# A change to a kernel

A Trainium2 kernel in raw Bass. Each change is traced through the code before it is run; then its result is given, and at the end why.

## The inputs

From the reference program:

~~~python
D_MODEL = 1024
BATCH = 1
SEQ = 256
DEPTH = 1
CHUNK = 64
EPS = 1e-6
ROPE_THETA = 10000.0
A_HEADS = 8
A_DK = 64
A_DV = 64
CONV_K = 4
B_HEADS = 8
B_KV_HEADS = 2
B_HD = 64
IDX_HEADS = 8
IDX_HD = 64
TOPK_MAX = 256
N_GROUPS = 4
EXPERTS_PER_GROUP = 4
N_EXPERTS = N_GROUPS * EXPERTS_PER_GROUP
TOPK_IN_GROUP = 2
D_EXPERT = 256
A_QK_W = A_HEADS * A_DK
A_V_W = A_HEADS * A_DV
B_Q_W = B_HEADS * B_HD
B_KV_W = B_KV_HEADS * B_HD
CONV_W = 2 * A_QK_W + A_V_W
IN_SPLITS = (
    ("a_q", A_QK_W), ("a_k", A_QK_W), ("a_v", A_V_W), ("a_z", A_V_W),
    ("a_beta", A_HEADS), ("a_alpha", A_HEADS),
    ("b_q", B_Q_W), ("b_k", B_KV_W), ("b_v", B_KV_W),
    ("i_q", IDX_HEADS * IDX_HD), ("i_k", IDX_HD), ("i_w", IDX_HEADS),
    ("gate_a", D_MODEL), ("gate_b", D_MODEL),
)
D_IN = sum(n for _, n in IN_SPLITS)
PLE_DIM = 256
HG_HEADS = 4
HG_DK = 128
HG_DV = 128
HG_KW = HG_HEADS * HG_DK
HG_VW = HG_HEADS * HG_DV
HG_CHUNK = 64
FOX_HEADS = 8
FOX_DH = 64
FOX_BLOCK = 128
def setup_inputs(seed=0):
    out = dict(first_inputs(seed))
    for name, value in second_inputs(seed + 1).items():
        if name != "x":
            out[name + "_2"] = value
    return out
def setup_inputs(seed=0):
    import zlib
    import numpy as np
    out = dict(_drawn_inputs(seed))
    spreads = {}
    factors = {'b_gate': 7.952,
     'a_norm_g': 3.815,
     'norm2_g': 2.89,
     'b_router_expert': 4.98,
     'norm_mix_g_2': 5.257,
     'hg_lb_logits_2': 8.0,
     'hg_onorm_g_2': 8.0,
     'fox_q_norm_g_2': 8.0,
     'fox_k_norm_g_2': 8.0,
     'norm_ffn_g_2': 15.409,
     'norm_ple_g_2': 200.0,
     'w_ple_gate_2': 23.808,
     'p_2': 8.0,
     'w_ple_proj_2': 8.0}
    for name, (base, spread) in spreads.items():
        noise = np.random.default_rng([zlib.crc32(name.encode()), seed]).standard_normal(out[name].shape)
        drawn = base * np.exp(spread * noise) if base else spread * noise
        out[name] = jnp.asarray(drawn.astype(out[name].dtype))
    for name, factor in factors.items():
        out[name] = (out[name] * factor).astype(out[name].dtype)
    return out
~~~

## The kernel

This version passes the check below. Parts that the changes do not touch are left out, as marked.

~~~python
from contextlib import ExitStack
import concourse.bass as bass
from concourse import mybir
F32 = mybir.dt.float32
F32R = mybir.dt.float32r
BF16 = mybir.dt.bfloat16
I32 = mybir.dt.int32
ALU = mybir.AluOpType
ACT = mybir.ActivationFunctionType
X = mybir.AxisListType.X
P = 128
S = 256
NT = S // P
# ... lines 14 to 22 left out
Z_Z, Z_BETA, Z_ALPHA, Z_BQ, Z_BV, Z_IQ, Z_IW, TOK_W = 0, 512, 520, 528, 1168, 1296, 1872, 1880
# ... lines 24 to 26 left out
HEADS, HD = 8, 64
# ... lines 28 to 31 left out
N_EXP = N_GROUPS * PER_GROUP
# ... lines 33 to 50 left out
def two_block_program(nc, x, positions, norm1_g, w_in, b_gate, conv_w, a_log, dt_bias, a_norm_g,
# ... lines 52 to 58 left out
    with ctx:
        def sb(name, shape, dt=F32):
            return ctx.enter_context(nc.sbuf_tensor(name, shape, dt))
        def sem(name):
            return ctx.enter_context(nc.semaphore(name))
# ... lines 64 to 124 left out
        raw = sb("raw", [P, RAW, CH])
        w_hi = sb("w_hi", [P, SPL, CH], F32R)
        w_lo = sb("w_lo", [P, SPL, CH], F32R)
        x_tok = sb("x_tok", [P, NT, DM])
        h_hi = sb("h_hi", [P, KD, S], F32R)
        h_lo = sb("h_lo", [P, KD, S], F32R)
        o_hi = sb("o_hi", [P, 8, S], F32R)
        o_lo = sb("o_lo", [P, 8, S], F32R)
        rt_hi = sb("rt_hi", [P, KD, 28], F32R)
        rt_lo = sb("rt_lo", [P, KD, 28], F32R)
        rt_raw = sb("rt_raw", [P, KD, 28])
        ident = sb("ident", [P, P])
        upto = sb("upto", [P, P])
        after = sb("after", [P, P])
        ones = sb("ones", [P, P])
        ident_bf = sb("ident_bf", [P, P], BF16)
        future_bf = sb("future_bf", [P, P], BF16)
        lvl = sb("lvl", [P, len(LEVELS), P])
        rows = sb("rows", [R_ALL, P])
        chan = sb("chan", [P, R_ALL])
        rep = sb("rep", [P, C_ALL])
        pos_i = sb("pos_i", [P, NT], I32)
        pos_f = sb("pos_f", [P, NT])
        cs = sb("cs", [P, 2, NT, 32])
# ... lines 149 to 154 stand in the diff
        ps = ctx.enter_context(nc.psum_tensor("ps", [P, 8 * 512], F32))
        def bank(b, n=1):
            return ps[:, 512 * b:512 * (b + n)]
        def view(off, *shape, of=arena):
            n = 1
            for s in shape:
                n *= s
            v = of[:, off:off + n]
            if len(shape) == 2:
                v = v.rearrange("p (a b) -> p a b", a=shape[0])
            if len(shape) == 3:
                v = v.rearrange("p (a b c) -> p a b c", a=shape[0], b=shape[1])
            if len(shape) == 4:
                v = v.rearrange("p (a b c d) -> p a b c d", a=shape[0], b=shape[1], c=shape[2])
            return v
        def by_row(x):
            return x.rearrange("p t (j k) -> p t k j", k=KD)
        def mid(ap, n):
            return ap.unsqueeze(1).broadcast_to([ap.shape[0], n, ap.shape[1]])
        def last(ap, n):
            return ap.unsqueeze(len(ap.shape)).broadcast_to(list(ap.shape) + [n])
        def split3(ap, a):
            return ap.rearrange("p (a b) -> p a b", a=a)
# ... lines 178 to 183 left out
        z_t = view(3760, 12, S + 3)
        y_t = view(6868, 12, S)
        qkv = view(9940, NT, CONV_W)
        q_t, k_t, kb_t = ([view(first + 512 * n, 2, S) for first in (14036, 19924)] for n in range(3))
        v_b, k_b, kb_g, k_dec = (view(first, NT, 512) for first in (3760, 4784, 5808, 7892))
        gate = view(6868, 16, S)
        q_dec, q_dec_t = view(13012, NT, 512), view(17108, NT, 4, P)
        g_mask, dec, a_t, qk_t = (view(first, NT, HEADS, CHUNK) for first in (10964, 11988, 13012, 18900))
        lev = view(10964, NT, HEADS, CHUNK), view(9940, NT, HEADS, CHUNK)
        inv, inv_t, prod = (view(14036 + 1024 * n, NT, HEADS, CHUNK) for n in range(3))
# ... lines 194 to 202 left out
        ro_t = view(15060, 11, S)
        score, work = view(3760, NT, S), view(4272, NT, S)
        prob = view(10964, NT, HEADS, S)
        rel = view(10964, NT, HEADS, S)
        prob_t = view(15060, 24, P)
        ga, gb = [view(18448 + 1024 * c, 4, S) for c in range(2)], (view(5808, 4, S), view(8208, 4, S))
        act_s2, act_p2 = (view(4096 + 1024 * n, 2, NT, D_EXP) for n in range(2))
        place = view(6144, NT, S)
        x_cols = view(18448, KD, S)
        xs_hi, xs_lo = (view(8192 + 2048 * n, KD, S, of=arena_rounded) for n in range(2))
        y_hi, y_lo = (view(12288 + 2048 * n, 2, DM, of=arena_rounded) for n in range(2))
        place_t = view(16384, 2, S, of=arena_rounded)
        count = view(20500, S)
        act_s = view(4096, 2, 2, S)
        act_p = view(5120, 2, 2, S)
        xg = view(8600, NT, DM)
        cols_t = view(20000, S)
        root_rep, root_diag = view(20700, S), view(20956, NT, P)
        z2 = view(0, NT, TOK_W2)
        hq, hk, hb, hd, he = (view(5136 + 1024 * n, 8, P) for n in range(5))
        hx = view(10256, 2, 8, P)
        hsc = view(12304, 8, P)
        hqb, hkd, hkd_t, hs0 = (view(10256 + 512 * n, 4, P) for n in range(4))
        ho, hsq = view(9232, NT, 512), view(8208, NT, 512)
# ... lines 227 to 233 stand in the diff
        res = view(4096, NT, DM)
        nrm2 = split3(small[:, 472:504], 2)
        ssg4, ssg = split3(small[:, 512:516], 2), small[:, 516:518]
        rms4, rstd4 = small[:, 518:522], small[:, 522:526]
        ssq4 = split3(small[:, 506:510], 2)
        primed = small[:, 510:511]
        ssq, rms, rstd = small[:, 0:2], small[:, 2:4], small[:, 4:6]
        sp1, sp2, sp3 = split3(small[:, 16:32], 2), split3(small[:, 32:48], 2), split3(small[:, 48:64], 2)
        beta, glog = split3(small[:, 64:80], 2), split3(small[:, 80:96], 2)
        e_g, e_gl = split3(small[:, 96:112], 2), split3(small[:, 112:128], 2)
        nrm = split3(small[:, 128:160], 2)
        fade = split3(small[:, 160:168], 2)
        mx, nmx, den, rden = (split3(small[:, 160 + 16 * n:176 + 16 * n], 2) for n in range(4))
        top8 = small[:, 224:232]
        iw = split3(small[:, 232:248], 2)
        rl = split3(small[:, 248:288], 2)
        ga1, ga2 = split3(small[:, 288:296], 2), split3(small[:, 296:304], 2)
        gs1, gs2, gs3 = small[:, 304:306], small[:, 306:308], small[:, 308:310]
        el, e1h, e2h, ea = (split3(small[:, 312 + 8 * n:320 + 8 * n], 2) for n in range(4))
        tie, group4 = small[:, 344:348], small[:, 404:408]
        seq = small[:, 348:352]
        scal, slot_scal = split3(small[:, 96:130], 2), split3(small[:, 130:164], 2)
        key4, ord4, start4, order_f = (small[:, 164 + 4 * n:168 + 4 * n] for n in range(4))
        in_group, slot2 = split3(small[:, 180:188], 2), small[:, 188:190]
        cmp16, sel16 = split3(small[:, 192:208], 4), split3(small[:, 208:224], 4)
        tok_pos = split3(small[:, 224:232], 2)
        comb = split3(small[:, 352:384], 2)
        lb, lbc, lbt = small[:, 384:388], small[:, 388:392], small[:, 392:396]
        alog = small[:, 396:404]
        sp4 = split3(small[:, 408:424], 2)
        ttmp = split4(small[:, 424:456], 2, 4)
# ... lines 265 to 270 stand in the diff
        w_high, w_ready, w_used = sem("w_high"), sem("w_ready"), sem("w_used")
        s_x1 = sem("x_second_tile_loaded")
        s_first_row = sem("first_norm_gains_loaded")
        s_x, s_rows, s_rep, s_pos, s_rt = sem("x_loaded"), sem("rows_loaded"), sem("rep_loaded"), sem("pos_loaded"), sem("router_loaded")
        s_p = sem("p_loaded")
        s_pool, s_const = sem("pool_step"), sem("constants_ready")
        s_act, s_dve = sem("act_step"), sem("dve_step")
        s_chan_ps, s_chan = sem("setup_vectors_in_psum"), sem("channel_vectors_ready")
        s_rt_hi, s_rt_lo = sem("router_high"), sem("router_split")
        s_sq, s_ms, s_rt_n, s_xn, s_xt, s_hhi, s_h = (sem(n) for n in (
            "squares_summed", "mean_square", "root", "x_normed", "x_transposed", "h_high", "h_ready"))
        (s_conv_ev, s_tap, s_conv, s_silu_y, s_tok_ev, s_yt, s_qkv, s_beta, s_spe,
         s_spx, s_spm, s_glog, s_gsum, s_eg, s_l2s, s_l2r, s_qn, s_heads_ps, s_heads,
         s_gmask, s_dps, s_dexp, s_kkqk, s_at, s_inv0, s_inv0_ps, s_inv0_ev, s_lev,          s_prod_ps, s_prod, s_dinv, s_inv, s_wt_ps, s_wt, s_v_ps, s_v, s_st_ps, s_st,
         s_o_ps, s_o, s_ors, s_orr, s_zs, s_on, s_ot_ps, s_ohi, s_o_ready) = (sem(n) for n in (
# ... lines 286 to 296 left out
        (s_trig, s_sin, s_roped, s_ro_ps, s_ro, s_rel_ps, s_rel, s_log_ps, s_msk, s_nmx, s_exp,
         s_prob, s_pt_ps, s_pt, s_pv_ps, s_pv_hi, s_bout) = (sem(n) for n in (
# ... lines 299 to 302 left out
        s_dinvd, s_invd = sem("correction_of_inverse_in_psum"), sem("inverse_rows_updated")
        s_x_half = sem("x_half_ready")
        s_xg = sem("x_times_gain_ready")
        s_down_half, s_diag, s_rrep_ps, s_rrep = (sem(n) for n in (
            "first_half_of_down_in_psum", "root_diagonal_ready", "root_rows_in_psum", "root_rows_ready"))
        s_scaled, s_gate_sc, s_ple_half = (sem(n) for n in (
# ... lines 309 to 311 left out
        (s_gate, s_merge, s_merge_hi, s_merged,
         s_small_ps, s_rlm, s_rle, s_comb, s_silu, s_prod2,
         s_ahi, s_a, ) = (sem(n) for n in (
# ... lines 315 to 318 left out
        (s_sp_ps, s_sp_act, s_turned, s_y_hi, s_group, s_place, s_xs, s_sl, s_order, s_y) = (sem(n) for n in (
# ... lines 320 to 324 left out
        (s_hev, s_lbe, s_lbs, s_fg, s_logf, s_hd, s_he, s_hx, s_hsc_ps, s_hsc,
         s_hkd, s_hg_ps, s_hg_ev) = (sem(n) for n in (
            "hg_in_sbuf", "lb_shifted", "lb_exps", "forget_ready", "log_forget_ready",
            "level_distance", "level_decay", "level_operand", "level_scores_in_psum",
            "level_scores_taken", "edge_operands",
            "hg_kd_state_and_out_in_psum", "hg_kd_state_and_out_ready"))
        s_ga = sem('first_branch_gated')
# ... lines 332 to 339 stand in the diff
            return c // 2, slice(CHUNK * (c % 2), CHUNK * (c % 2) + CHUNK)
        def by_keys(j):
            if j < 2:
                return 0, slice(j, 8, 2)
            h0 = (j - 2) % 2 + 4 * ((j - 2) // 2)
            return 1, slice(h0, h0 + 3, 2)
        def heads_of(j):
# ... lines 347 to 354 left out
        def _(sp):
# ... lines 356 to 399 left out
            for c in range(2):
                for t in range(NT):
                    cols = slice(512 * c, 512 * c + 512)
                    sp.wait_ge(s_result, 2 * c + t + 1)
                    sp.dma_start(out[0][P * t:P * t + P, cols], res[:, t, cols]).then_inc(s_out, 16)
            sp.wait_ge(s_out, 64)
        @block.gpsimd
        def _(pool):
            n_pool = [0]
            def step(ins):
                n_pool[0] += 1
                ins.then_inc(s_pool, 1)
                pool.wait_ge(s_pool, n_pool[0])
# ... lines 413 to 415 left out
            pool.memset(ones[:, :], 1.0).then_inc(s_const, 1)
            pool.wait_ge(s_const, 2)
            pool.tensor_copy(ident_bf[:, :], ident[:, :]).then_inc(s_const, 1)
# ... lines 419 to 438 left out
            for c in range(2):
# ... lines 440 to 442 left out
                pool.tensor_copy(ident_c[rows_c], ident[rows_c, rows_c]).then_inc(s_const, 1)
# ... lines 444 to 453 left out
            for c in range(8):
                pool.wait_ge(s_gate_ev2, c + 1)
                g = gate2[:, 2 * c:2 * c + 2, :]
                pool.tensor_tensor(g, g, mid(root_rep, 2), ALU.mult).then_inc(s_gate_sc, 1)
        @block.scalar
        def _(act):
            n_act, split_at = [0], [0]
            def step(ins):
                n_act[0] += 1
                ins.then_inc(s_act, 1)
                act.wait_ge(s_act, n_act[0])
            def ahead(i, end=N_CH):
                while split_at[0] < min(i + SPL, end):
# ... lines 467 to 471 left out
                    act.activation(w_hi[:, j % SPL, 0:kt * n], raw[:, j % RAW, 0:kt * n],
                                   ACT.Copy).then_inc(w_high, 1)
# ... lines 474 to 481 left out
            def first_norm():
                act.wait_ge(s_const, 2)
                act.activation(primed, ones[:, 0:1], ACT.Sqrt)
                for t in range(NT):
# ... lines 486 to 489 left out
                    act.activation(rms[:, t:t + 1], rms[:, t:t + 1], ACT.Sqrt).then_inc(s_rt_n, 1)
# ... lines 491 to 501 left out
            def norm(n, turn, row, between=lambda: None):
# ... lines 503 to 510 left out
                act.activation(rms, rms, ACT.Sqrt).then_inc(s_rt_n, 1)
            def final_and_mix():
# ... lines 513 to 525 left out
                act.activation(rms4, rms4, ACT.Sqrt).then_inc(s_rt_n, 2)
# ... lines 527 to 535 left out
            for c in range(6):
                ahead(CONV[c])
                act.wait_ge(w_used, CONV[c] + 1)
                act.activation(z_t[:, 2 * c:2 * c + 2, 3:S + 3], split3(bank(conv_bank(c)), 2),
                               ACT.Copy).then_inc(s_conv_ev, 1)
# ... lines 541 to 544 left out
            act.activation(rt_hi[:, :, :], rt_raw[:, :, :], ACT.Copy).then_inc(s_rt_hi, 1)
            def tok_in(b):
                act.wait_ge(w_used, TOK[b][1] + 1)
                act.activation(z_tok[:, :, TOK_BLK * b:TOK_BLK * (b + 1)],
                               split3(bank(4 + 2 * (b % 2), 2), 2)[:, :, 0:TOK_BLK],
                               ACT.Copy).then_inc(s_tok_ev, 1)
# ... lines 551 to 555 left out
            def gate_out(G, c, dst, ev):
                act.wait_ge(w_used, G[c] + 1)
                act.activation(dst[:, 2 * c:2 * c + 2, :], split3(bank(6 + c % 2), 2),
                               ACT.Copy).then_inc(ev, 1)
# ... lines 560 to 575 left out
            for j in range(6):
                act.wait_ge(s_yt, j + 1)
                t, g = j // 3, j % 3
                act.activation(qkv[:, t, 512 * g:512 * g + 512], bank(j % 4), ACT.Copy).then_inc(s_qkv, 1)
            ahead(TOK[1][1])
            act.wait_ge(s_l2s, 1)
            act.activation(nrm, nrm, ACT.Sqrt).then_inc(s_l2r, 1)
# ... lines 583 to 588 left out
            act.activation(small[:, 384:392], small[:, 384:392], ACT.Exp).then_inc(s_lbe, 1)
# ... lines 590 to 595 left out
            act.activation(small[:, 96:128], bank(2)[:, 0:32], ACT.Exp).then_inc(s_eg, 1)
# ... lines 597 to 603 left out
            def turned(dst, n, first_bank, sig, done):
                for j in range(n):
                    act.wait_ge(sig, j + 1)
                    act.activation(dst(j), bank(first_bank(j)), ACT.Copy).then_inc(done, 1)
# ... lines 608 to 619 left out
            for t in range(NT):
                act.wait_ge(s_inv0_ps, t + 1)
                act.activation(inv[:, t].rearrange("p a b -> p (a b)"), bank(t), ACT.Copy).then_inc(s_inv0_ev, 1)
            for n in range(1, len(C_LEVELS)):
                for t in range(NT):
# ... lines 625 to 627 left out
                    act.activation(prod[:, t].rearrange("p a b -> p (a b)"), bank(t), ACT.Copy).then_inc(s_prod, 1)
            gate_out(GATE, 1, gate, s_gate_ev)
            def new_values_in(c):
                t, rows_c = at_chunk(c)
                act.wait_ge(s_v_ps, c + 1)
                act.activation(v_new[rows_c, t, :], bank((0, 5, 6, 5)[c])[rows_c, :], ACT.Copy).then_inc(s_v, 1)
            def delta_out_in(c):
                t, rows_c = at_chunk(c)
                act.wait_ge(s_o_ps, c + 1)
                act.activation(o_tok[rows_c, t, :], bank((1, 2, 3, 1)[c])[rows_c, :], ACT.Copy).then_inc(s_o, 1)
# ... lines 638 to 646 left out
            def out_high(n, first_bank):
                for b in range(2):
                    act.wait_ge(s_ot_ps, 2 * n + b + 1)
                    act.activation(o_hi[:, 2 * b:2 * b + 2, :], split3(bank(first_bank + b), 2),
                                   ACT.Copy).then_inc(s_ohi, 1)
            for j in range(6):
                act.wait_ge(s_ro_ps, j + 1)
                n = 2 if j < 5 else 1
                act.activation(ro_t[:, 2 * j:2 * j + n, :], split3(bank(j), 2)[:, 0:n, :],
                               ACT.Copy).then_inc(s_ro, 1)
            gate_out(GATE, 2, gate, s_gate_ev)
            act.wait_ge(s_ors, 1)
            act.activation(nrm[:, :, 0:8], nrm[:, :, 0:8], ACT.Sqrt).then_inc(s_orr, 1)
# ... lines 660 to 679 left out
            def prob_tiles(dst, base):
                for j in range(6):
                    act.wait_ge(s_pt_ps, base + j + 1)
                    act.activation(dst[:, 4 * j:4 * j + 4, :].rearrange("p a b -> p (a b)"),
                                   bank(j % 4), ACT.Copy).then_inc(s_pt, 1)
            def attention_high(base):
                for b in range(2):
                    act.wait_ge(s_pv_ps, base + b + 1)
                    act.activation(o_hi[:, 4 + 2 * b:6 + 2 * b, :], split3(bank(2 + b), 2),
                                   ACT.Copy).then_inc(s_pv_hi, 1)
# ... lines 690 to 695 left out
            def merge_high(PR, first):
                for c in range(2):
                    ahead(PR[1][c])
                    act.wait_ge(s_merge, first + c + 1)
                    act.activation(h_hi[:, 4 * c:4 * c + 4, :], ga[c], ACT.Copy).then_inc(s_merge_hi, 1)
# ... lines 701 to 704 left out
            def ffn(F, first):
                for e in range(len(F)):
# ... lines 707 to 710 left out
                    act.wait_ge(s_prod2, first + e + 1)
                    b = 2 * (e % 2)
                    act.activation(o_hi[:, b:b + 2, :], act_p[:, e % 2], ACT.Copy).then_inc(s_ahi, 1)
# ... lines 714 to 732 left out
            def act_high_of(s):
                act.wait_ge(s_turned, s + 1)
                b, n = 2 * (s % 2), P * len(WINDOWS[s // PER_GROUP])
                act.activation(o_hi[:, b:b + 2, 0:n], split3(bank(TURN_BANKS[s]), 2)[:, :, 0:n],
                               ACT.Copy).then_inc(s_ahi, 1)
            def slots_out_high(w, c):
                act.activation(y_hi[:, w, 512 * c:512 * c + 512], bank(2 * w + c), ACT.Copy).then_inc(s_y_hi, 1)
            def sparse_experts():
                for s in range(N_EXP):
# ... lines 742 to 744 left out
                    if s == 0:
                        act.wait_ge(s_sp_ps, PS_PLACE_T)
                        act.activation(place_t, split3(bank(2), 2), ACT.Copy).then_inc(s_sp_act, 1)
# ... lines 748 to 769 left out
            act.activation(primed, ones[:, 0:1], ACT.Sqrt)
# ... lines 771 to 773 left out
            act.activation(rms, rms, ACT.Sqrt).then_inc(s_rt_n, 1)
            def cols_to_sbuf(b, n, count):
                act.wait_ge(s_cols_ps, count)
                act.activation(cols_t[0:n, :], bank(b)[0:n, 256:512], ACT.Copy).then_inc(s_cols, 1)
# ... lines 778 to 791 left out
            def tok_out(b):
                act.wait_ge(w_used, TOK2[b][1] + 1)
                act.activation(z2[:, 0, 512 * b:512 * b + 512], bank(4 + 2 * (b % 2)), ACT.Copy,
                               scale=rstd4[:, 2:3])
                act.activation(z2[:, 1, 512 * b:512 * b + 512], bank(5 + 2 * (b % 2)), ACT.Copy,
# ... lines 797 to 799 left out
            for t in range(NT):
                act.activation(z2[:, t, Z2_F:Z2_F + 8], bank(6)[:, 8 * t:8 * t + 8], ACT.Copy,
# ... lines 802 to 816 left out
            act.activation(hkd_t.rearrange("p a b -> p (a b)"), bank(0), ACT.Copy).then_inc(s_hg_ev, 1)
            ahead(GATE2[0])
            act.wait_ge(s_l2s, 2)
            act.activation(nrm2, nrm2, ACT.Sqrt).then_inc(s_l2r, 1)
            act.wait_ge(s_hg_ps, 2)
            act.activation(hs0.rearrange("p a b -> p (a b)"), bank(1), ACT.Copy).then_inc(s_hg_ev, 1)
            gate_out(GATE2, 0, gate2, s_gate_ev2)
# ... lines 824 to 831 stand in the diff
                act.wait_ge(s_fq_ps, j + 1)
# ... lines 833 to 838 stand in the diff
            gate_out(GATE2, 5, gate2, s_gate_ev2)
            def logits_in_psum(t, h):
                b, n = key_bank(t, h)
                return split3(bank(b), 4 if t == 0 else 2)[:, n, :]
            exps(prob2, logits_in_psum, 1.0, 2)
            gate_out(GATE2, 6, gate2, s_gate_ev2)
            gate_out(GATE2, 7, gate2, s_gate_ev2)
# ... lines 846 to 856 left out
            act.wait_ge(s_p_ps, 1)
            act.activation(o_hi[:, 4:6, :], split3(bank(6), 2), ACT.Copy).then_inc(s_p_hi, 1)
            norm(5, 4, R_NPLE, lambda: ahead(PLEP))
            act.wait_ge(s_rrep, 3)
            for c in range(2):
                ahead(PLEG[c][0])
                ahead(PLEG[c][1])
                for t in range(NT):
# ... lines 865 to 868 left out
                    act.activation(res[:, t, 512 * c:512 * c + 512], bank(2 * c + t), ACT.Sigmoid,
                                   scale=r_ple[:, t:t + 1]).then_inc(s_plg, 1)
        @block.tensor
        def _(pe):
# ... lines 873 to 876 left out
            def weights_still(i, outs, a_hi, a_lo, turn=None, ks=None, first=0, last=True):
# ... lines 878 to 881 left out
                for c, o in enumerate(outs):
                    cols = slice(P * (first + c), P * (first + c) + P)
# ... lines 884 to 969 left out
            pe.transpose(bank(7)[:, 0:8], rows[R_N1:R_N1 + 8, :], ident[0:8, 0:8]).then_inc(s_chan_ps, 1)
            turn_x(0)
            for c in range(6):
# ... lines 973 to 983 left out
                if c == 0:
                    pe.wait_ge(s_rows, 128)
                    pe.wait_ge(s_chan, 1)
                    pe.transpose(bank(7)[:, 0:R_ALL], rows[:, :], ident[0:R_ALL, 0:R_ALL]).then_inc(s_chan_ps, 1)
# ... lines 988 to 994 left out
            def project(PR, n, c, j, qs=range(4)):
                outs = [split3(bank(PROJ_BANK[n][c][j] + q // 2), 2)[:, q % 2, :] for q in qs]
                weights_still(PR[j][c], outs, o_hi[:, 4 * j:4 * j + 4], o_lo[:, 4 * j:4 * j + 4], first=qs[0],
                              last=qs[-1] == 3)
# ... lines 999 to 1270 left out
            def small_cols(b, cols, ks, turn=None):
# ... lines 1272 to 1278 left out
                if ks[-1] == KD - 1:
                    m.then_inc(s_cols_ps, 1)
# ... lines 1281 to 1288 left out
            def turn_cols(b, n, count, sig):
                pe.wait_ge(s_cols, count)
# ... lines 1291 to 1307 left out
            def ranks():
# ... lines 1309 to 1314 left out
                pe.matmul(o[:, 8:12], ones[:, :], ga1[:, 1, :], start=False, stop=True).then_inc(s_sp_ps, 1)
# ... lines 1316 to 1369 left out
            def sparse_experts():
# ... lines 1371 to 1384 left out
                last = N_EXP - 1
# ... lines 1386 to 1395 left out
            def ffn(F, first, begun, before_last):
                for e in range(len(F) + 1):
                    if e < len(F):
                        if e >= 2:
                            pe.wait_ge(s_prod2, first + e - 1)
# ... lines 1401 to 1409 left out
                    if e >= 1:
                        pe.wait_ge(s_a, first + e)
# ... lines 1412 to 1423 left out
            first = [[split3(bank(c), 2)[:, j, :] for j in range(2)] for c in range(2)]
# ... lines 1425 to 1458 left out
            for h in range(HG_HEADS):
                m = pe.transpose(bank(0)[:, P * h:P * h + P], hkd[:, h, :], ident[:, :])
# ... lines 1461 to 1463 left out
            pe.wait_ge(s_hg_ev, 1)
# ... lines 1465 to 1469 left out
            pe.wait_ge(s_hg_ev, 2)
# ... lines 1471 to 1478 left out
            pe.wait_ge(s_qn, 3)
            pe.wait_ge(s_tok_ev, N_TOK_BLK + 5)
            for j in range(4):
                for c in range(4):
                    b, t = 2 * j + c // 2, c % 2
                    m = pe.transpose(bank((4, 5, 0, 1)[j])[:, P * c:P * c + P],
# ... lines 1485 to 1496 stand in the diff
                for j in (j0, j0 + 1):
# ... lines 1498 to 1509 stand in the diff
            gate_chunk(GATE2, 7, s_gate_ev2)
            turn_probs(prob2, 2)
            prob_times_v(prob2_t, lambda s, h: z2[:, s, Z2_V + HD * h:Z2_V + HD * h + HD], 6)
            project(PROJ2, 1, 0, 0)
            mix(PROJ2, OUT2, 1)
            weights_still(FFN[0][0], first_gate, h_hi, h_lo, 3, range(0, 4))
# ... lines 1516 to 1520 left out
            def turn_p():
                pe.wait_ge(s_p, 16)
                for k in range(2):
                    for t in range(NT):
                        m = pe.transpose(split3(bank(6), 2)[:, k, P * t:P * t + P],
                                         p_tok[:, t, P * k:P * k + P], ident[:, :])
                m.then_inc(s_p_ps, 1)
            ffn(FFN, N_EXP, ((0, 0), (0, 1)), turn_p)
            pe.wait_ge(s_p_ready, 1)
# ... lines 1530 to 1542 left out
        def _(dve):
            n_dve, split_at = [0], [0]
            mult, add_, sub = ALU.mult, ALU.add, ALU.subtract
            def step(ins):
                n_dve[0] += 1
                ins.then_inc(s_dve, 1)
                dve.wait_ge(s_dve, n_dve[0])
# ... lines 1550 to 1553 left out
            def ahead(i, end=N_CH):
                while split_at[0] < min(i + SPL, end):
# ... lines 1556 to 1558 left out
                    dve.tensor_tensor(w_lo[:, j % SPL, 0:kt * n], raw[:, j % RAW, 0:kt * n],
                                      w_hi[:, j % SPL, 0:kt * n].bitcast(F32), sub).then_inc(w_ready, 1)
                    split_at[0] += 1
            def low(turn, gains, bs=range(4)):
                for b in bs:
                    dve.wait_ge(s_hhi, 8 * (turn - (turn > 1)) + 2 * b + 2)
                    for k in (2 * b, 2 * b + 1):
                        src = bank(TURN_BANK[turn][b] if turn else b)
                        dve.scalar_tensor_tensor(h_lo[:, k, :], split3(src, 2)[:, k % 2, :],
                                                 gains[:, k:k + 1],
                                                 h_hi[:, k, :].bitcast(F32), mult, sub).then_inc(s_h, 1)
# ... lines 1570 to 1599 left out
            def root_rows(b, count):
                dve.wait_ge(s_rrep_ps, count)
                dve.tensor_copy(root_rep, bank(b)[:, 0:S]).then_inc(s_rrep, 1)
                dve.wait_ge(s_rrep, count)
            def final_and_mix():
                def times_gain(c):
                    cols = slice(512 * c, 512 * c + 512)
                    dve.tensor_tensor(xg[:, :, cols], x_tok[:, :, cols],
                                      mid(rep[:, C_FIN + 512 * c:C_FIN + 512 * c + 512], NT), mult).then_inc(s_xg, 1)
# ... lines 1609 to 1637 left out
            dve.tensor_tensor(lbc, l1, lbt, sub).then_inc(s_lbs, 1)
# ... lines 1639 to 1672 left out
            dve.tensor_tensor(rt_lo[:, :, :], rt_raw[:, :, :], rt_hi[:, :, :].bitcast(F32),
                              sub).then_inc(s_rt_lo, 1)
# ... lines 1675 to 1677 left out
            def softplus(n, ln_count, meanwhile=lambda: None):
                dve.scalar_tensor_tensor(sp2, sp1, -1.0, sp1, mult, ALU.min).then_inc(s_spe, 1)
# ... lines 1680 to 1703 left out
            dve.scalar_tensor_tensor(glog, sp1, -1.0, mid(alog, 2), mult, mult).then_inc(s_glog, 1)
# ... lines 1705 to 1721 left out
            def rope(t, part):
                first, heads = ((Z_BQ, 10), (Z_IQ, 9))[part]
# ... lines 1724 to 1742 left out
            def by_decay(dst, first):
                for odd in range(2):
                    of = [v.rearrange("p t (a b) i -> p (t a) b i", b=2)[:, :, odd, :] for v in (dst, dec)]
# ... lines 1746 to 1750 left out
            for t in range(NT):
                step(dve.tensor_tensor(prod[:, t], a_t[:, t], mid(lvl_c[:, 0, :], HEADS), mult))
                dve.tensor_tensor(inv_t[:, t], mid(ident_c, HEADS), prod[:, t], sub).then_inc(s_inv0, 1)
# ... lines 1754 to 1758 left out
            for n in range(1, len(C_LEVELS)):
                for t in range(NT):
# ... lines 1761 to 1763 left out
                    if n < len(C_LEVELS) - 1:
                        dve.wait_ge(s_dinvd, k)
                        dve.tensor_tensor(inv[:, t], inv[:, t], split3(bank(2 + t), HEADS), sub).then_inc(s_invd, 1)
                    dve.wait_ge(s_dinv, k)
                    dve.tensor_tensor(inv_t[:, t], inv_t[:, t], split3(bank(4 + t), HEADS), sub).then_inc(s_inv, 1)
# ... lines 1769 to 1793 left out
            def o_norm(o, o_sq, n, heads, dim, gain, z, middle):
                o3 = o.rearrange("p t (h d) -> p (t h) d", d=dim)
                dve.wait_ge(s_o if n == 0 else s_hg_ev, 4 if n == 0 else 3)
# ... lines 1797 to 1799 left out
                dve.tensor_scalar(nr, nr, 1.0 / dim, EPS, mult, add_).then_inc(s_ors, 1)
                middle()
                dve.wait_ge(s_orr, n + 1)
# ... lines 1803 to 1810 left out
            def out_low(n, first_bank):
                for b in range(2):
                    dve.wait_ge(s_ohi, 2 * n + b + 1)
                    dve.tensor_tensor(o_lo[:, 2 * b:2 * b + 2, :], split3(bank(first_bank + b), 2),
                                      o_hi[:, 2 * b:2 * b + 2, :].bitcast(F32), sub).then_inc(s_o_ready, 1)
# ... lines 1816 to 1857 left out
            def masked(t):
                for j in (range(2), range(2, 6))[t]:
# ... lines 1860 to 1862 left out
                    dve.tensor_tensor(prob[:, t, hs, 0:k], split3(bank(j), n),
                                      mid(work[:, t, 0:k], n), add_).then_inc(s_msk, 1)
# ... lines 1865 to 1897 left out
            def attention_low(n):
                for b in range(2):
                    dve.wait_ge(s_pv_hi, 2 * n + b + 1)
                    dve.tensor_tensor(o_lo[:, 4 + 2 * b:6 + 2 * b, :], split3(bank(2 + b), 2),
                                      o_hi[:, 4 + 2 * b:6 + 2 * b, :].bitcast(F32), sub).then_inc(s_bout, 1)
# ... lines 1903 to 1907 left out
            def mix(PR, OU, n, row, end=N_CH):
                for c in range(2):
# ... lines 1910 to 1919 left out
                    dve.tensor_tensor(h_lo[:, 4 * c:4 * c + 4, :], ga[c], h_hi[:, 4 * c:4 * c + 4, :].bitcast(F32),
                                      sub).then_inc(s_merged, 1)
# ... lines 1922 to 1935 left out
            def p_low():
                dve.wait_ge(s_p_hi, 1)
                dve.tensor_tensor(o_lo[:, 4:6, :], split3(bank(6), 2), o_hi[:, 4:6, :].bitcast(F32),
                                  sub).then_inc(s_p_ready, 1)
            def ffn(F, first, before_sum):
                for e in range(len(F)):
                    ahead(F[e][0])
                    dve.wait_ge(w_used, F[e][0] + 1)
                    if e >= 2:
                        dve.wait_ge(s_a, first + e - 1)
# ... lines 1946 to 1949 left out
                    dve.wait_ge(s_silu, first + e + 1)
# ... lines 1951 to 1953 left out
                    dve.wait_ge(s_ahi, first + e + 1)
                    b = 2 * (e % 2)
                    dve.tensor_tensor(o_lo[:, b:b + 2, :], act_p[:, e % 2], o_hi[:, b:b + 2, :].bitcast(F32),
                                      sub).then_inc(s_a, 1)
# ... lines 1958 to 1970 left out
            def gathered_low(k):
                dve.wait_ge(s_sp_act, SB_GATHER + k)
                dve.scalar_tensor_tensor(xs_lo[:, k, :], bank((4 + k) % 8)[:, 0:S], gain_p[:, k:k + 1],
                                         xs_hi[:, k, :].bitcast(F32), mult, sub).then_inc(s_xs, 1)
            def act_low_of(s):
                dve.wait_ge(s_ahi, s + 1)
                b, n = 2 * (s % 2), P * len(WINDOWS[s // PER_GROUP])
                dve.tensor_tensor(o_lo[:, b:b + 2, 0:n], split3(bank(TURN_BANKS[s]), 2)[:, :, 0:n],
                                  o_hi[:, b:b + 2, 0:n].bitcast(F32), sub).then_inc(s_a, 1)
            def slots_out_low(w, c):
                dve.wait_ge(s_y_hi, 2 * w + c + 1)
                cols = slice(512 * c, 512 * c + 512)
                dve.tensor_tensor(y_lo[:, w, cols], bank(2 * w + c), y_hi[:, w, cols].bitcast(F32),
                                  sub).then_inc(s_y, 1)
# ... lines 1985 to 2041 left out
            dve.tensor_tensor(gl, gl, last(gs1, 4), sub).then_inc(s_rlm, 1)
            step(dve.tensor_reduce(gs3, el, X, ALU.max))
            dve.tensor_tensor(el, el, last(gs3, 4), sub).then_inc(s_rlm, 1)
# ... lines 2045 to 2100 left out
            for c in range(4):
# ... lines 2102 to 2105 left out
                dve.tensor_tensor(split3(dst, 2), split3(bank(c), 2), mid(root_rep, 2), mult).then_inc(s_scaled, 1)
# ... lines 2107 to 2121 left out
            for u in range(8):
                m = mark(dve.tensor_tensor_scan(hb[:, u, :], ones[:, :], hd[:, u, :], 0.0, mult, add_))
            dve.wait_ge(s_dve, m)
            flat_b, flat_d, flat_e, flat_k, flat_q = (v.rearrange("p a b -> p (a b)") for v in (hb, hd, he, hk, hq))
            for n in range(len(LEVELS) + 1):
                if n < len(LEVELS):
# ... lines 2128 to 2130 left out
                    dve.tensor_tensor(dl[:, :, 0:s], middle, bl[:, :, 0:s], sub)
                    dve.tensor_tensor(dl[:, :, s:2 * s], bl[:, :, s:2 * s], middle, sub).then_inc(s_hd, 1)
# ... lines 2133 to 2135 left out
                mask = ident[:, :] if n == 0 else lvl[:, n - 1, :]
                dve.copy_predicated(hsc, mid(mask, 8).bitcast(I32), split3(bank(2 * (n % 2), 2), 8)).then_inc(s_hsc, 1)
# ... lines 2138 to 2149 left out
            tb, te, tk, tq = by_tile
            dve.tensor_tensor(te[:, :, 0, :], tb[:, :, 0, P - 1:P].broadcast_to([P, HG_HEADS, P]), tb[:, :, 0, :], sub)
            dve.tensor_copy(te[:, :, 1, :], tb[:, :, 1, :]).then_inc(s_hd, 1)
            dve.wait_ge(s_he, len(LEVELS) + 1)
            dve.tensor_tensor(hqb, tq[:, :, 1, :], te[:, :, 1, :], mult)
            dve.tensor_tensor(hkd, tk[:, :, 0, :], te[:, :, 0, :], mult).then_inc(s_hkd, 1)
# ... lines 2156 to 2164 stand in the diff
                step(dve.tensor_tensor(fsq, qk, qk, mult))
                step(dve.tensor_reduce(nrm2[:, t, :], h64(fsq), X, add_))
            dve.tensor_scalar(nrm2, nrm2, 1.0 / HD, EPS, mult, add_).then_inc(s_l2s, 1)
            ahead(GATE2[0])
            dve.wait_ge(s_l2r, 2)
            step(dve.reciprocal(nrm2, nrm2))
            step(dve.tensor_scalar(nrm2[:, :, 0:8], nrm2[:, :, 0:8], HD ** -0.5, None, mult))
            for t in range(NT):
                qk = h64(z2[:, t, Z2_Q:Z2_V])
                m = mark(dve.tensor_tensor(qk, qk, last(nrm2[:, t, :], HD), mult))
            dve.wait_ge(s_dve, m)
            for t in range(NT):
                for first, c in ((Z2_Q, C_QN), (Z2_K, C_KN)):
                    v = h64(z2[:, t, first:first + 512])
                    m = dve.tensor_tensor(v, v, mid(rep[:, c:c + HD], 8), mult)
            m.then_inc(s_qn, 1)
# ... lines 2181 to 2189 stand in the diff
            ahead(GATE2[5])
            softmax(prob2, lambda t: [(by_keys(j)[1], split3(bank(j), len(heads_of(j))),
                                       lambda j=j: dve.wait_ge(s_fl_ps, j + 1))
                                      for j in range(6) if by_keys(j)[0] == t], 1.0, 2)
            ahead(GATE2[6])
            ahead(GATE2[7])
# ... lines 2196 to 2213 left out
            for c in range(2):
                for t in range(NT):
                    cols = slice(512 * c, 512 * c + 512)
                    dve.wait_ge(s_plg, 2 * c + t + 1)
                    step(dve.tensor_tensor(res[:, t, cols], res[:, t, cols], bank(4 + 2 * c + t), mult))
                    dve.tensor_tensor(res[:, t, cols], res[:, t, cols], x_tok[:, t, cols], add_).then_inc(s_result, 1)
# ... lines 2220 to 2246 left out
~~~

## The check

Each version is built for the chip and then run in the instruction-level simulator with its race detector on. The run must end, and the outputs must be finite and agree with the reference within bounds. A version can fail by a data race, a semaphore race, a deadlock, NaN or inf, wrong values, a read of memory that it has not written, or a refusal by the build. The simulator fills memory that was never written with NaN and refuses most reads of bytes that still belong to an earlier tile.

## Change 1, to the kernel above

~~~diff
--- before.py
+++ after.py
@@ -149,6 +149,7 @@
         small = sb("small", [P, 640])
         gain_p = sb("gain_p", [P, KD])
         order_i = sb("order_i", [P, N_GROUPS], I32)
+        pick = sb("pick", [P, 8], F32R)
         with nc.sbuf_tensor("arena_rounded", [P, 21460], F32R) as arena_rounded:
             pass
         arena = sb("arena", [P, 21460])
@@ -227,7 +228,7 @@
         fsq = view(13328, 1024)
         gate2 = view(14352, 16, S)
         qk2_t = view(5136, 8, S)
-        f_mask = view(7184, NT, HEADS, P)
+        decay_rows = view(7184, S, of=arena_rounded)
         prob2 = view(9232, NT, HEADS, S)
         prob2_t = view(5136, 24, P)
         p_tok = view(8192, NT, PLE)
@@ -265,6 +266,7 @@
         turns = split3(small[:, 512:576], 2)
         over = split3(small[:, 576:640], 2)
         top8b = small[:, 464:472]
+        glog_twice = split3(small[:, 536:616], 2)
         gain_mix = small[:, 456:464]
         r_moe, r_ffn, r_ple = small[:, 526:528], small[:, 528:530], small[:, 530:532]
         w_in_sem = [sem(f"chunk_loaded_{i}") for i in range(RAW)]
@@ -332,8 +334,8 @@
         s_cols_ps, s_cols = sem("small_columns_in_psum"), sem("small_columns_in_sbuf")
         s_ff, s_gate_ev, s_gate_ev2 = (sem(n) for n in (
             "forget_logits_in_sbuf", "gate_logits_in_sbuf", "gate_logits_in_sbuf_2"))
-        (s_fq_ps, s_fq, s_fmask, s_fl_ps, s_p_ps, s_p_hi, s_p_ready, s_plg,          s_result, s_out) = (sem(n) for n in (
-            "fox_heads_in_psum", "fox_heads_ready", "forget_operand", "fox_logits_in_psum",
+        (s_fq_ps, s_fq, s_frows, s_fl_ps, s_p_ps, s_p_hi, s_p_ready, s_plg,          s_result, s_out) = (sem(n) for n in (
+            "fox_heads_in_psum", "fox_heads_ready", "forget_rows", "fox_logits_in_psum",
             "p_turned", "p_high", "p_ready", "ple_gate_ready",
             "result_ready", "result_stored"))
         def at_chunk(c):
@@ -824,8 +826,6 @@
             act.wait_ge(s_hg_ps, 3)
             act.activation(ho, split3(bank(2, 2), 2), ACT.Copy).then_inc(s_hg_ev, 1)
             gate_out(GATE2, 1, gate2, s_gate_ev2)
-            act.wait_ge(s_ors, 2)
-            act.activation(nrm[:, :, 0:4], nrm[:, :, 0:4], ACT.Sqrt).then_inc(s_orr, 1)
             act.activation(z2[:, :, Z2_G:Z2_G + 512], z2[:, :, Z2_G:Z2_G + 512],
                            ACT.Silu).then_inc(s_zs, 1)
             for j in range(4):
@@ -833,6 +833,10 @@
                 act.activation(qk2_t[:, 2 * j:2 * j + 2, :], split3(bank((4, 5, 0, 1)[j]), 2),
                                ACT.Copy).then_inc(s_fq, 1)
             gate_out(GATE2, 2, gate2, s_gate_ev2)
+            act.wait_ge(s_ors, 2)
+            act.activation(nrm[:, :, 0:4], nrm[:, :, 0:4], ACT.Sqrt).then_inc(s_orr, 1)
+            act.wait_ge(s_cols_ps, 2)
+            act.activation(decay_rows[0:40], bank(2)[0:40, 0:S], ACT.Copy).then_inc(s_cols, 1)
             gate_out(GATE2, 3, gate2, s_gate_ev2)
             gate_out(GATE2, 4, gate2, s_gate_ev2)
             out_high(1, 2)
@@ -1485,12 +1489,18 @@
                                      z2[:, t, Z2_Q + P * b:Z2_Q + P * b + P], ident[:, :])
                 m.then_inc(s_fq_ps, 1)
             gate_chunk(GATE2, 3, s_gate_ev2)
+            pe.wait_ge(s_frows, 1)
+            pe.wait_ge(s_hg_ev, 3)
+            pe.matmul(bank(2)[0:40, 0:P], glog_twice[:, 0, :], upto[:, :], start=True, stop=True)
+            pe.matmul(bank(2)[0:40, P:S], glog_twice[:, 0, :], ones[:, :], start=True, stop=False)
+            pe.matmul(bank(2)[0:40, P:S], glog_twice[:, 1, :], upto[:, :], start=False, stop=True).then_inc(s_cols_ps, 1)
             gate_chunk(GATE2, 4, s_gate_ev2)
             pe.wait_ge(s_on, 2)
+            pe.wait_ge(s_frows, 2)
             turn_out(ho, 2)
             gate_chunk(GATE2, 5, s_gate_ev2)
             pe.wait_ge(s_fq, 4)
-            pe.wait_ge(s_fmask, 1)
+            pe.wait_ge(s_frows, 2)
             pe.wait_ge(s_o_ready, 4)
             for j0 in both_parities(lambda h: qk2_t[:, h // 2, :], lambda h: qk2_t[:, 4 + h // 2, :], None, True):
                 t = by_keys(j0)[0]
@@ -1498,12 +1508,8 @@
                     hs = heads_of(j)
                     for n, h in enumerate(hs):
                         o = split3(bank(j), len(hs))[:, n, :]
-                        if t == 1:
-                            pe.matmul(o[:, 0:P], ones[:, :], f_mask[:, 0, h, :], start=False, stop=False)
-                            pe.matmul(o[:, 0:P], upto[:, :], last(glog[:, 1, h], P),
-                                      start=False, stop=False)
                         own = o[:, P * t:P * t + P]
-                        pe.matmul(own, upto[:, :], f_mask[:, t, h, :], start=False, stop=False)
+                        pe.matmul(o, last(pick[0:40, h], P), decay_rows[0:40, 0:P * (t + 1)], start=False, stop=False)
                         m = pe.matmul(own, ident_bf[:, :], future_bf[:, :], start=False, stop=(n == len(hs) - 1))
                     m.then_inc(s_fl_ps, 1)
             gate_chunk(GATE2, 6, s_gate_ev2)
@@ -2156,9 +2162,13 @@
             dve.wait_ge(s_ff, 2)
             step(dve.tensor_tensor(sp1, z2[:, :, Z2_F:Z2_F + 8], mid(rep[:, C_FB:C_FB + 8], 2), add_))
             step(dve.tensor_scalar(sp1, sp1, -1.0, None, mult))
+            dve.scalar_tensor_tensor(pick[:, :], ident[:, 0:8], -1.0, ident[:, 32:40], mult, sub)
+            step(dve.memset(glog_twice, 0.0))
             softplus(1, 3)
             ahead(LVL2[7])
-            step(dve.tensor_scalar(glog, sp1, -1.0, None, mult))
+            for first in (0, 32):
+                m = dve.tensor_scalar(glog_twice[:, :, first:first + 8], sp1, -1.0, None, mult)
+            m.then_inc(s_frows, 1)
             dve.wait_ge(s_tok_ev, N_TOK_BLK + 4)
             for t in range(NT):
                 qk = z2[:, t, Z2_Q:Z2_V]
@@ -2181,9 +2191,9 @@
             ahead(GATE2[1])
             o_norm(ho, hsq, 1, HG_HEADS, HG_D, rep[:, C_ONORM:C_ONORM + HG_D], z2[:, :, Z2_G:Z2_G + 512],
                    lambda: ahead(GATE2[2]))
-            for t in range(NT):
-                m = dve.tensor_tensor(f_mask[:, t], mid(after[:, :], 8), last(glog[:, t], P), mult)
-            m.then_inc(s_fmask, 1)
+            dve.wait_ge(s_cols, 2)
+            dve.tensor_tensor(decay_rows[32:40], bank(2)[32:40, 0:S], decay_rows[32:40].bitcast(F32),
+                              sub).then_inc(s_frows, 1)
             ahead(GATE2[3])
             ahead(GATE2[4])
             out_low(1, 2)
~~~

### Trace

1. The diff, hunk by hunk:
   - `pick`, [P, 8] F32R, is a new SBUF tensor of 32 bytes per partition.
   - `f_mask` (columns 7184 to 9231) gives way to `decay_rows` (7184 to 7439, through `arena_rounded`).
   - `glog_twice` is `small[:, 536:616]`, shape [P, 2, 40].
   - `s_fmask` becomes `s_frows`.
   - ACT: the second `s_ors` wait and square root move behind `gate_out(GATE2, 2)`. A copy bank 2 -> `decay_rows[0:40]` is added, waiting `s_cols_ps` 2 and incrementing `s_cols`.
   - PE: three matmuls into bank 2 are added after gate chunk 3, plus `s_frows` waits. In the logits one F32R matmul replaces up to three.
   - DVE: builds `pick`, zeroes and fills `glog_twice`, and later writes `decay_rows[32:40]` after `s_cols` 2.

2. Does the algebra hold? Before, query i and key j received the sum of glog over j < k <= i, which is C_i - C_j. Now `pick[r,h]` is -1 at r = h and at r = 32 + h, else zero, so the product is -(row h + row 32+h). Row h is C_j rounded and row 32+h is the remainder, so -C_j is added. C_i is constant along a softmax row and cancels. For t=0 the widths are 128 and 128, for t=1 256 and 256.

3. Is C correct across tiles? Columns 0:P use `upto` on tile 0. Columns P:S use `ones` on tile 0 with start, then `upto` on tile 1 without start. The second start clears written-bits of the bank, not data, and the finished first half is never accumulated again. The third matmul finds its bits set. M = 40 covers quadrants 0 and 1. Rows 8 to 31 come from zeroed columns, so no unwritten row enters K = 40.

4. Operands. `pick` is written as F32R by DVE from two inputs that both start at partition 0. `decay_rows` is written as F32R by ACT and then by DVE. DVE's last write has output, PSUM input and SBUF input all at partition 32, with one input from PSUM. `last(pick[0:40, h], P)` is [40, 128] with step 0. The Trainium skill's PSUM page gives no obstacle on the output side, since the result is fp32 within one bank. It does not speak of a step-0 F32R stationary operand, so a small build risk stays.

5. Who else holds these bytes? `qk2_t` ends at 5136 + 2048 = 7184, exactly below. `hb` covers 7184 to 8207. Its DVE uses precede `s_frows` 1 in DVE order, PE waits for that, and ACT's new write is meant to follow PE. `prob2_t` (5136 to 8207) overlaps, but its ACT writes wait on `s_pt_ps`, which PE raises after the logits. MATMULs complete in program order, so that closes. `glog_twice` lies within `turns` (512:576) and `over` (576:640), named beside the block-one routing fields. `r_ple` stops at 532 and `rms4`, `rstd4` at 526. The uses of `turns` and `over` are left out.

6. DVE neighbours. `step(dve.memset(glog_twice, 0.0))` waits for completion before both fills write. `s_frows` 1 sits on the second fill. Vector work is strict FIFO, and the first fill is followed by the one that signals. The removed `step` protected `glog`, whose reads in this block are gone.

7. Bank 2. The old content is `ho`, read by `split3(bank(2, 2), 2)` with `s_hg_ev` 3, and PE waits for 3 before the new matmuls. The qk transposes use banks 4, 5, 0, 1 and the gates 6, 7. `turn_out(ho, 2)` rewrites bank 2 only after `s_frows` 2, which DVE raises after its read, and that read follows ACT's through `s_cols`. ACT and DVE thus do not read the bank together, provided the counts mean what they say.

8. Do they? `cols_to_sbuf(b, n, count)`, `small_cols` and `turn_cols(b, n, count, sig)` use these two semaphores already. With exactly one earlier call, target 2 is this copy. With two (router and forget columns), 2 is already met and ACT would read bank 2 too early. The calls are left out. The parameters `count` and `sig` hint at more than one call. Both new targets, on ACT and on DVE, agree on one earlier use. The printed lines do not decide it, and it remains the largest doubt.

9. Deadlock? ACT: `gate_out(2)`, then `s_ors` 2. DVE raises `s_ors` and runs `ahead(GATE2[2])` in `middle()` before waiting `s_orr` 2, so ACT's later square root cannot block it. DVE then waits `s_cols` 2 before `ahead(GATE2[3])`, while PE must pass gate chunk 3 first. `ahead(i)` splits up to `i + SPL`, so `ahead(GATE2[2])` already covers the next chunk if SPL is at least 2 and the chunks are adjacent; both values are left out. Gate chunk 3 reuses bank 7, released by `gate_out(GATE2, 1)`. Chunk 4 reuses bank 6, released by `gate_out(2)`. PE waits `s_on` 2, which needs no later PE work.

10. Does K = 40 bring a row-tile collision? It uses the low rows, while odd heads' scores use partitions 64 to 127. Pairs are j0 = 0, 2, 4, and `by_keys` makes j0 even-headed. Bank j0's low-row products follow low-row scores. Between the odd bank's scores and its first K = 40 product stand full-height `ident_bf` matmuls that need every row group. Different row tiles are therefore not adjacent in one bank.

11. Logit reads. PE waits `s_frows` 2, which follows the ACT high rows through `s_cols` and the DVE low rows. `pick` was written earlier on DVE. Softmax with row maxima absorbs the larger offsets; the size of the future mask is left out.

12. Weighing. The riskiest new access is ACT's read of bank 2 under `act.wait_ge(s_cols_ps, 2)`, closed by the third matmul's `.then_inc(s_cols_ps, 1)` if one increment came before. If two came before, a data race on bank 2 would be met first. No printed line shows a fault, and the rest of the handshake is complete, so a pass is forecast with real doubt about that count.

Verdict before the run: it passes the check (chance of passing: 62 in 100).

### Result

The version failed with a data race.

~~~text
PsumBankConflict: PSUM bank conflict (core 0): PE WRITE(ps) and the earlier PE WRITE(ps) both use PSUM bank 1, partitions 0-31, and nothing orders them: the earlier instruction is PE instruction #4290 and engine PE is only synchronized with PE instructions through #4234. PSUM collision: two Tensor Engine matmuls from different row tiles (stationary operands at SBUF partitions 64 and 0, tiling mode 64x128) write the same PSUM bank quadrant (partitions 0-127 and 0-127) without ordering. The PE array runs different row tiles of one tiling mode concurrently; on trn2 this is NRT error 1004 (PSUM_COLLISION) at 4 or more fp32 columns per matmul and silently wrong sums at 1-2 columns.
Prior Instruction I-6333 :  PE Matmult out=[dt.float32@ps_set+896:[[4096, 128], [1, 128]]] in=[dt.float32@arena_set+1380368:[[21460, 64], [1, 128]], dt.float32@arena_set+1379344:[[21460, 64], [1, 128]]] start_tensor_calc=False stop_tensor_calc=False tile_size=(64, 128) tile_position=(64, 0) 
Current Instruction I-6342 :  PE Matmult out=[dt.float32@ps_set+512:[[4096, 128], [1, 128]]] in=[dt.float32r@arena_rounded_set+7184:[[21460, 40], [1, 128]], dt.float32r@pick_set+1:[[8, 40], [0, 128]]] start_tensor_calc=False stop_tensor_calc=False tile_size=(64, 128) tile_position=(0, 0) 
~~~

## Trying a fix

The earlier write, I-6333, starts at `ps` column 896: head 7's scores, stationary operand at partition 64, in bank 1. The current one, I-6342, starts at column 512: the new K = 40 product for head 1 (`pick_set+1`), row tile 0, same bank. The eight instructions between them fit bank 0's four `decay_rows` and four `ident_bf` matmuls. Step 10 took those full-height matmuls for an order, but the check counts PE synchronized only through #4234. The line `pe.matmul(o, last(pick[0:40, h], P), ...)` set it off; the products it replaced had full height. A repair must make completed odd-head scores precede each odd bank's first product. The even bank's `s_fl_ps` increment follows them, so a wait on it covers banks 1, 3 and 5 without filling unused operand rows.

~~~diff
--- before.py
+++ after.py
@@ -1506,4 +1506,6 @@
                 t = by_keys(j0)[0]
                 for j in (j0, j0 + 1):
+                    if j > j0:
+                        pe.wait_ge(s_fl_ps, j)
                     hs = heads_of(j)
                     for n, h in enumerate(hs):
~~~

For j = 1, 3 and 5 the wait asks for j increments, all issued by the even bank's last matmul, which follows both banks' scores. Matmuls complete in order, so the partition-64 writes are finished before the K = 40 product starts. PE waits only for its own earlier work, so no deadlock arises. The remaining risk is a fault hidden so far: later overlaps in `small` or the arena, or the accuracy of the split sums. Chance of passing: 83 in 100.

The patched version passed the check.

The run confirms that three waits, at j = 1, 3 and 5, satisfy the check; the patched version was not run on a chip. The patch cures the fault and keeps the whole change. Of the j increments that each wait asks for, only the last comes from the even bank of the same pair, so "all issued by the even bank's last matmul" is wrong; the earlier ones come from the banks before it. "A repair must" is too narrow: a full-height product needs no wait. That `both_parities` issues each pair's scores first rests on left-out lines for banks 3 and 5.

## Why change 1 failed

The deciding rule is in the message and on the Trainium skill's PSUM page: different row tiles of one tiling mode may not write one bank quadrant unordered. The checker takes nothing from the `ident_bf` matmuls between. In the kernel before, the products printed after the scores used all 128 rows (`upto`, `ones`, `ident_bf`), so none was a second row tile of the 64-row mode. The run was in the simulator, so it does not show whether a chip would collide with the full-height matmuls in between.

The trace in hindsight. Step 10 went wrong. It found the right pair of row tiles, then closed with "Different row tiles are therefore not adjacent in one bank". Non-adjacency was taken for ordering, on no stated rule. The PSUM page quotes that software must ensure the synchronization; the printed loop of the failing version has no wait between the odd bank's scores and its first `pick` product. What the step placed between them was right, though it gave no number: four `ident_bf` matmuls stand there for j0 = 0.

Step 4 looked at the output bank and the step of 0, but not at what a height of 40 does to the tile. Its statement that the PSUM page gives no obstacle on the output side was false, because the row-tile rule on that page is one.

Step 8 made the `s_cols_ps` and `s_cols` counts the largest doubt. The patched version keeps both targets of 2 and passes, so no second fault shows there. Step 12's "No printed line shows a fault" was false: `pick[0:40, h]` was printed, and step 10 itself places the odd heads' scores at partitions 64 to 127.

To carry over. When a change makes a matmul run in a row tile, compare its tiling mode and row tile with those of the other matmuls that write the same PSUM bank and quadrant, and see that writes from different row tiles of one mode are ordered. Do not count full-height matmuls in between as ordering for this checker.
